# A change to a kernel

A Trainium2 kernel in raw Bass. Each change is traced through the code before it is run; then its result is given, and at the end why.

## The inputs

From the reference program:

~~~python
D_MODEL = 1024
BATCH = 1
SEQ = 1024
DEPTH = 2
GRID_W = 64
CTX_LEN = 256
EPS = 1e-6
ROPE_THETA = 10000.0
Q_BLOCK = 128
MIX_HALF = D_MODEL // 2
A_HEAD_DIM = 64
A_HEADS = MIX_HALF // A_HEAD_DIM
A_KV_HEADS = A_HEADS // 4
A_GROUP = A_HEADS // A_KV_HEADS
B_NOPE_DIM = 64
B_ROPE_DIM = 32
B_V_DIM = 64
B_HEADS = MIX_HALF // B_V_DIM
B_Q_RANK = D_MODEL // 4
B_KV_RANK = D_MODEL // 8
C_WIDTH = MIX_HALF
C_ORDER = 2
C_SHORT_K = 3
C_POS_EMB = 33
C_FILTER_HIDDEN = 64
C_DECAY_TARGET = 1e-2
C_DECAY_FRAC_SHORT = 0.3
C_DECAY_FRAC_LONG = 1.5
D_INNER = MIX_HALF
D_HEAD_DIM = 64
D_HEADS = D_INNER // D_HEAD_DIM
D_GROUPS = 2
D_STATE = 128
D_CONV_K = 3
D_CHUNK = 128
FF_HIDDEN = 4 * D_MODEL
A_SCALE = A_HEAD_DIM ** -0.5
B_SCALE = (B_NOPE_DIM + B_ROPE_DIM) ** -0.5
EVEN_KV_SIZES = (A_KV_HEADS * A_HEAD_DIM, A_KV_HEADS * A_HEAD_DIM, B_KV_RANK, B_ROPE_DIM)
EVEN_Q_SIZES = (A_HEADS * A_HEAD_DIM, B_Q_RANK)
EVEN_KV_COLS = sum(EVEN_KV_SIZES)
ODD_Z = D_INNER
~~~

The reference program's inputs, by name, type and shape:

~~~text
x: float32 [1, 1024, 1024]
c: float32 [1, 1024]
ctx: float32 [1, 256, 1024]
c_ctx: float32 [1024]
ada_w: float32 [2, 1024, 6144]
ada_b: float32 [2, 6144]
norm_g: float32 [2, 4, 1024]
ff_w1: float32 [2, 1024, 4096]
ff_w2: float32 [2, 4096, 1024]
at_w_in: float32 [1, 1024, 1184]
at_w_out: float32 [1, 1024, 1024]
ga_q_norm: float32 [1, 64]
ga_k_norm: float32 [1, 64]
ml_q_norm: float32 [1, 256]
ml_kv_norm: float32 [1, 128]
ml_w_q_up: float32 [1, 256, 768]
ml_w_kv_up: float32 [1, 128, 1024]
lc_w_in: float32 [1, 1024, 3088]
lc_w_out: float32 [1, 1024, 1024]
hy_short_w: float32 [1, 3, 1536]
hy_short_b: float32 [1, 1536]
hy_w1: float32 [1, 33, 64]
hy_b1: float32 [1, 64]
hy_w2: float32 [1, 64, 64]
hy_b2: float32 [1, 64]
hy_w3: float32 [1, 64, 2048]
hy_freq: float32 [1, 64]
hy_skip: float32 [1, 2, 512]
mb_conv_w: float32 [1, 3, 1024]
mb_conv_b: float32 [1, 1024]
mb_a_log: float32 [1, 2, 8]
mb_dt_bias: float32 [1, 2, 8]
mb_d_skip: float32 [1, 8]
mb_norm: float32 [1, 512]
~~~

## The kernel

This version passes the check below. Parts that the changes do not touch are left out, as marked.

~~~python
from contextlib import ExitStack, contextmanager
import math
import numpy as np
import concourse.bass as bass
from concourse import mybir
F32 = mybir.dt.float32
F32R = mybir.dt.float32r
ACT = mybir.ActivationFunctionType
ALU = mybir.AluOpType
AX = mybir.AxisListType
P = 128
D = 1024
KT = D // P
LAT, CTX = 1024, 256
TOK = LAT + CTX
CHUNKS = [(0, 512), (512, 512), (1024, 256)]
STREAMS = [(0, LAT), (LAT, CTX)]
# ... lines 18 to 21 left out
BANK = 512
# ... lines 23 to 28 left out
SQUARES_AT = 5
SHIFT_A, SCALE_A, GATE_A, SHIFT_M, SCALE_M, GATE_M = range(6)
# ... lines 31 to 38 left out
STAGES = []
def tile(nc, mem, name, shape, side="left", dtype=F32):
    return mem.enter_context(nc.sbuf_tensor(name, shape, dtype, side=side, allow_name_mangling=True))
def tile_r(nc, mem, name, shape, side="left"):
    return tile(nc, mem, name, shape, side, F32R)
@contextmanager
def stage(nc, names):
    STAGES.append(names)
    sems = [nc.alloc_semaphore(f"{n}_{len(STAGES)}") for n in names.split()]
    with ExitStack() as mem:
        yield mem, sems
    nc.clear_and_free_semaphores(sems)
    nc.all_engine_barrier(sem_only=True)
# ... lines 52 to 60 left out
            def _(sp):
                for dst, src in ((g.vec, d["vec"]), (g.ident, d["ident"]), (g.ones, d["ones"]), (g.cond, d["cond"])):
                    sp.dma_start(dst[:], src).then_inc(loaded, 16)
            @block.scalar
            def _(act):
                act.wait_ge(loaded, 64)
                act.activation(g.cond[:], g.cond[:], ACT.Silu).then_inc(cond_ready, 1)
            @block.vector
            def _(dve):
                dve.memset(g.eps[:], EPS).then_inc(gain_ready, 1)
                dve.wait_ge(loaded, 64)
                dve.tensor_scalar(vec(g, "gain_q"), vec(g, "gain_q"), A_SCALE, None, ALU.mult).then_inc(gain_ready, 1)
ADA_PIECES = 6 * D // BANK
def fold_gains(g, dve, layer, folded):
    for n, part in enumerate((SCALE_A, GATE_A, SCALE_M, GATE_M)):
        gains = vec(g, "norm_g", (layer * 4 + n) * 16, 16)
        now = g.mod[:, layer, part].rearrange("p k s -> p (k s)")
        if part in (SCALE_A, SCALE_M):
# ... lines 79 to 81 left out
def adaln_0(nc, g, d):
    SLOTS, PIECES, GROUPS = 4, ADA_PIECES, 4
    PART = BANK // P
    with stage(nc, "w_in0 w_in1 w_in2 w_in3 sel_in product read_out turned biased folded") as (mem, sems):
# ... lines 86 to 89 left out
        src = d["ada_w"]
# ... lines 91 to 94 left out
            def _(sp):
                sp.dma_start(sel[:], d["group_selector"]).then_inc(sel_in, 16)
                for s in range(SLOTS):
                    sp.dma_start(w[:, s], src[s]).then_inc(w_in[s], 16)
                with sp.Fori(1, PIECES // SLOTS) as i:
                    for s in range(SLOTS):
                        sp.wait_ge(product, (i - 1) * SLOTS + (s + 1))
                        sp.dma_start(w[:, s], src[bass.ds(i * SLOTS + s, 1)].rearrange("a p k n -> p (a k) n")).then_inc(w_in[s], 16)
# ... lines 103 to 121 left out
            def _(act):
                act.sem_inc(read_out, SLOTS)
                with act.Fori(0, PIECES // SLOTS) as i:
                    for s in range(SLOTS):
                        act.wait_ge(product, i * SLOTS + (s + 1))
                        act.activation(rows[:, s, :], g.ps[:, s, :], ACT.Copy).then_inc(read_out, 1)
            @block.vector
            def _(dve):
                dve.wait_ge(turned, PIECES)
                flat = g.mod[:, 0].rearrange("p a k s -> p (a k s)")
                dve.tensor_tensor(flat, acc, vec(g, "ada_b", 0, WIDTH), ALU.add).then_inc(biased, 1)
                dve.wait_ge(biased, 1)
                fold_gains(g, dve, 0, folded)
class Adaln1:
# ... lines 136 to 138 left out
        self.sel_in, self.made, self.copied, self.turned, self.biased, self.folded = sems[4:]
# ... lines 140 to 142 left out
        self.src, self.sel_src = d["ada_w"], d["group_selector"]
        self.bank = g.ps[:, 7, :]
# ... lines 145 to 152 left out
    def multiply(self, pe, i):
# ... lines 154 to 159 left out
        for half in range(2):
# ... lines 161 to 163 left out
        mm.then_inc(self.made, 1)
    def copy(self, act, i):
        if not 0 <= i < ADA_PIECES:
            return
        act.wait_ge(self.made, i + 1)
        if i >= 1:
            act.wait_ge(self.turned, i)
        act.activation(self.rows[:], self.bank, ACT.Copy).then_inc(self.copied, 1)
# ... lines 172 to 180 left out
    def bias(self, dve, i):
        if not 0 <= i < ADA_PIECES:
            return
        flat = self.g.mod[:, 1].rearrange("p a k s -> p (a k s)")
        dve.wait_ge(self.turned, i + 1)
        dve.tensor_tensor(flat[:, 8 * i:8 * i + 8], self.bank[:, 0:8], vec(self.g, "ada_b", 8 * (ADA_PIECES + i), 8), ALU.add).then_inc(self.biased, 1)
# ... lines 187 to 189 left out
def load(nc, pairs):
    with stage(nc, "loaded") as (mem, (loaded,)):
        with nc.Block() as block:
            @block.sync
            def _(sp):
                n = 0
                for dst, src in pairs:
                    for k in range(src.shape[1]):
                        sp.dma_start(dst[:, k, :], src[:, k, :]).then_inc(loaded, 16)
                        n += 1
                sp.wait_ge(loaded, 16 * n)
def chunks_of(tokens):
    return [(a, n) for a, n in CHUNKS if a < tokens]
def norm_modulate(nc, g, x_src, layer, scale_part, shift_part, tokens):
    streams = [(a, n) for a, n in STREAMS if a < tokens]
    with stage(nc, "x_in squared square_used logged rstd scaled shifted") as (mem, (x_in, squared, square_used, logged, rstd, scaled, shifted)):
        x = tile(nc, mem, "x", [P, KT, tokens])
        sq = tile(nc, mem, "norm_sq", [P, 2, tokens])
        rs = tile(nc, mem, "norm_rs", [P, tokens])
        total = g.ps[:, 0:3, :].rearrange("p b n -> p (b n)")[:, 0:tokens]
        with nc.Block() as block:
            @block.sync
            def _(sp):
                for k in range(KT):
                    sp.dma_start(x[:, k, :], x_src[:, k, 0:tokens]).then_inc(x_in, 16)
            @block.scalar
            def _(act):
                act.preload_act_table_set("natural_log_exp_and_others")
                act.wait_ge(x_in, 16 * KT)
                for k in range(KT):
                    if k >= 2:
                        act.wait_ge(square_used, k - 1)
                    act.activation(sq[:, k % 2, :], x[:, k, 0:tokens], ACT.Square).then_inc(squared, 1)
                act.wait_ge(square_used, KT)
                act.activation(rs[:], total, ACT.Ln, bias=g.eps[:], scale=1.0 / D).then_inc(logged, 1)
                act.wait_ge(logged, 1)
                act.activation(rs[:], rs[:], ACT.Exp, scale=-0.5).then_inc(rstd, 1)
                for k in range(KT):
                    act.wait_ge(scaled, len(streams) * (k + 1))
                    for s, (a, n) in enumerate(streams):
                        act.activation(g.h[:, k, a:a + n], g.h[:, k, a:a + n], ACT.Identity,
                                       bias=g.mod[:, layer, shift_part, k, s:s + 1]).then_inc(shifted, 1)
            @block.tensor
            def _(pe):
                for k in range(KT):
                    pe.wait_ge(squared, k + 1)
                    for a, n in chunks_of(tokens):
                        mm = pe.matmul(total[:, a:a + n], g.ones[:], sq[:, k % 2, a:a + n], start=(k == 0), stop=(k == KT - 1))
                    mm.then_inc(square_used, 1)
            @block.vector
            def _(dve):
                dve.wait_ge(rstd, 1)
                for k in range(KT):
                    for s, (a, n) in enumerate(streams):
# ... lines 244 to 389 stand in the diff
        self.product, self.after = product, after
        self.raw = tile(nc, mem, "w_raw", [P, 2, *shape])
        self.high, self.low = tile_r(nc, mem, "w_high", [P, 2, *shape]), tile_r(nc, mem, "w_low", [P, 2, *shape])
        self.pieces = len(after)
    def load(self, sp, t, src):
        if t >= 2:
            sp.wait_ge(self.split, t - 1)
        sp.dma_start(self.raw[:, t % 2], src).then_inc(self.raw_in[t % 2], 16)
    def round_piece(self, act, t):
# ... lines 399 to 403 left out
        act.activation(self.high[:, t % 2], self.raw[:, t % 2], ACT.Copy).then_inc(self.rounded, 1)
    def split_piece(self, dve, t):
        if t >= self.pieces:
            return
        dve.wait_ge(self.rounded, t + 1)
        dve.tensor_tensor(self.low[:, t % 2], self.raw[:, t % 2], self.high[:, t % 2], ALU.subtract).then_inc(self.split, 1)
    def product_of(self, pe, out, t, high, low, a, n):
        w_high, w_low = self.high[:, t % 2], self.low[:, t % 2]
        for k in range(KT):
            for i, (x, y) in enumerate(((w_high, high), (w_high, low), (w_low, high))):
                mm = pe.matmul(out, x[:, k, :], y[:, k, a:a + n], start=(k == 0 and i == 0), stop=(k == KT - 1 and i == 2))
        return mm
def mlp(nc, g, out, high, low, w, tokens):
    EIGHTHS, PIECES, HT, BANKS = 8, 8, 4, 4
    spans = chunks_of(tokens)
    C = len(spans)
    UP, DOWN = HT * C, 2 * HT * C
    ALL = UP + DOWN
    names = "w_in0 w_in1 w_rounded w_split product up_free down_free rectified squared rounded hid_split cleared"
    with stage(nc, names) as (mem, sems):
        w_in, (w_rounded, w_split, product, up_free, down_free, rectified, squared, rounded, hid_split, cleared) = sems[:2], sems[2:]
# ... lines 425 to 427 left out
        relu, square = tile(nc, mem, "hid_relu", [P, 2, BANK]), tile(nc, mem, "hid_square", [P, 2, BANK])
        def products_before(e, j):
            done = (j + 1) * C if j < HT else UP + (j + 1 - HT) * 2 * C
            return e * ALL + done
        with nc.Block() as block:
# ... lines 433 to 446 left out
            def _(pe):
                with pe.Fori(0, EIGHTHS) as e:
                    for j in range(PIECES):
                        pe.wait_ge(w_split, e * PIECES + (j + 1))
                        wh, wl = w_hi[:, j % 2], w_lo[:, j % 2]
                        if j < HT:
                            for c, (a, n) in enumerate(spans):
# ... lines 454 to 460 left out
                        else:
                            for half in range(2):
                                for c, (a, n) in enumerate(spans):
                                    u = ((j - HT) * 2 + half) * C + c
                                    pe.wait_ge(down_free, e * DOWN + (u + 1))
                                    if u < C:
                                        pe.wait_ge(hid_split, e * UP + ((HT - 1) * C + c + 1))
# ... lines 468 to 536 left out
def project_attention(nc, g, d, sc):
    TILES = 5
    units = [(t, a, n) for t in range(TILES) for a, n in CHUNKS]
    U = len(units)
    C = len(CHUNKS)
    names = "w_in tabs_in product raw_out squared meaned logged rstd normed rotated halves roped stored0 stored1"
    names += " ada_in0 ada_in1 ada_in2 ada_in3 sel_in made copied turned biased folded"
    with stage(nc, names) as (mem, sems):
        w_in, tabs_in, product, raw_out, squared, meaned, logged, rstd, normed, rotated, halves, roped = sems[:12]
# ... lines 546 to 550 left out
        raw, sq, rs, nrm, t1, t2, res = (tile(nc, mem, f"a_{x}", [P, 2, BANK]) for x in ("raw", "sq", "rs", "nrm", "t1", "t2", "res"))
# ... lines 552 to 649 left out
    with stage(nc, names) as (mem, sems):
# ... lines 651 to 658 left out
        sq = tile(nc, mem, "b_sq", [P, 3, BANK])
        raw = tile(nc, mem, "b_raw", [P, 3, BANK])
        rs = tile(nc, mem, "b_rs", [P, 2, BANK])
# ... lines 662 to 667 left out
        with nc.Block() as block:
# ... lines 669 to 685 left out
            def _(pe):
# ... lines 687 to 692 left out
                def mean(v):
# ... lines 694 to 697 left out
                    first = last_of[v] + 1 - len(groups[gi][0])
# ... lines 699 to 726 left out
            def _(act):
# ... lines 728 to 732 left out
                def root(v):
                    gi, a, n = gunits[v]
                    act.wait_ge(meaned, v + 1)
                    if v >= 2:
                        act.wait_ge(normed, last_of[v - 2] + 1)
                    act.activation(rs[:, v % 2, 0:n], g.ps[:, 6 + v % 2, 0:n], ACT.Ln, bias=g.eps[:], scale=1.0 / groups[gi][3]).then_inc(logged, 1)
                    act.wait_ge(logged, v + 1)
                    act.activation(rs[:, v % 2, 0:n], rs[:, v % 2, 0:n], ACT.Exp, scale=-0.5).then_inc(rstd, 1)
# ... lines 741 to 778 left out
    U = len(units)
# ... lines 780 to 863 left out
def attention(nc, g, sc, out):
    PAIRS = 4
    QB = 256
    steps = [(b, h, t) for b in range(TOK // QB) for h in range(2) for t in range(2)]
    S, B = len(steps), TOK // QB
# ... lines 869 to 890 left out
    for kind in range(2):
        rows = slice(0, (P, B_DK)[kind])
        items = (((0, 0), (0, 1), (1, 0)), ((0, 0), (0, 1), (1, 0), (1, 1)))[kind]
        I = len(items)
        COPIES = (2, 1)[kind]
        names = "raw_in0 raw_in1 v_in0 v_in1 rounded split scores maxed exped inverse probs filled emptied"
        with stage(nc, names) as (mem, sems):
# ... lines 898 to 905 left out
            neg_max, total, inv = (tile(nc, mem, f"row_{x}", [P, 4]) for x in ("max", "sum", "inv"))
            def source(pair, item):
                which, h = item
# ... lines 909 to 915 left out
            with nc.Block() as block:
# ... lines 917 to 935 left out
                def _(pe):
# ... lines 937 to 955 left out
                    def turn(x):
                        first = keys_of(block_of(x))[0]
# ... lines 958 to 1055 left out
def project_out(nc, g, src, w, out, tokens):
    PIECES, BANKS = KT, 4
    spans = chunks_of(tokens)
    C = len(spans)
    units = [(t, a, n) for t in range(PIECES) for a, n in spans]
    U = len(units)
    total = g.ps[:, SQUARES_AT:SQUARES_AT + 3, :].rearrange("p b n -> p (b n)")
    high, low = g.high, g.low
    with stage(nc, "raw_in0 raw_in1 w_rounded w_split src_rounded src_split product copied squared square_used") as (mem, sems):
        w_sems, (src_rounded, src_split, product, copied, squared, square_used) = sems[:4], sems[4:]
        ring = WeightRing(nc, mem, w_sems, product, [C * (t + 1) for t in range(PIECES)])
        sq = tile(nc, mem, "out_square", [P, 2, BANK])
        with nc.Block() as block:
            @block.sync
            def _(sp):
                for t in range(PIECES):
                    ring.load(sp, t, w[t])
            @block.tensor
            def _(pe):
                def add_squares(u):
                    t, a, n = units[u]
                    pe.wait_ge(squared, u + 1)
                    pe.matmul(total[:, a:a + n], g.ones[:], sq[:, u % 2, 0:n], start=(t == 0), stop=(t == PIECES - 1)).then_inc(square_used, 1)
# ... lines 1079 to 1113 left out
            def _(dve):
                ring.split_piece(dve, 0)
                for k in range(KT):
                    dve.wait_ge(src_rounded, k + 1)
                    dve.tensor_tensor(low[:, k, 0:tokens], src[:, k, 0:tokens], high[:, k, 0:tokens], ALU.subtract).then_inc(src_split, 1)
                for t in range(1, PIECES):
                    ring.split_piece(dve, t)
def project_mamba(nc, g, d, high, low, xbc, gate, dt, adt):
# ... lines 1122 to 1124 left out
    U, C = len(units), len(CHUNKS)
# ... lines 1126 to 1147 left out
            def _(sp):
                sp.dma_start(wdt[:], d["w_dt"]).then_inc(w_dt, 16)
                for t in range(TILES + Z_TILES):
                    ring.load(sp, t, d["w_xbc"][t] if t < TILES else d["w_z"][t - TILES])
# ... lines 1152 to 1257 left out
def scan_states(nc, g, d, xbc, gate, dt, adt, out):
    CH, H, HD, G = P, 8, 64, 2
# ... lines 1260 to 1263 left out
    U = len(units)
# ... lines 1265 to 1276 left out
            def _(sp):
                sp.dma_start(tri[:], d["triangles"]).then_inc(tri_in, 16)
                sp.wait_ge(tri_in, 16)
            @block.tensor
            def _(pe):
                for i, (c, kind) in enumerate(jobs):
                    if i >= 4:
                        pe.wait_ge(read_out, i - 3)
                    for t in range(4 if kind == 0 else 2):
                        mm = pe.transpose(g.ps[:, i % 4, t * P:(t + 1) * P], xbc[:, 4 * kind + t, c * CH:(c + 1) * CH], g.ident[:])
                    mm.then_inc(turned, 1)
            @block.scalar
            def _(act):
                for i, (c, kind) in enumerate(jobs):
                    act.wait_ge(turned, i + 1)
                    dst = xt[:, c, :] if kind == 0 else bt[:, c, :]
                    act.activation(dst, g.ps[:, i % 4, 0:dst.shape[1]], ACT.Copy).then_inc(read_out, 1)
# ... lines 1294 to 1469 left out
def gate_norm(nc, g, xbc, gate, y, out):
    T = 4
    with stage(nc, "skipped gated squared square_used logged rstd normed") as (mem, (skipped, gated, squared, square_used, logged, rstd, normed)):
        sq = tile(nc, mem, "norm_sq", [P, 2, LAT])
        rs = tile(nc, mem, "norm_rs", [P, LAT])
        total = g.ps[:, 0:2, :].rearrange("p b n -> p (b n)")
        with nc.Block() as block:
            @block.vector
            def _(dve):
                for t in range(T):
                    dve.scalar_tensor_tensor(out=y[:, t, :], in0=xbc[:, t, 0:LAT], scalar=vec(g, "d_skip", t), in1=y[:, t, :], op0=ALU.mult, op1=ALU.add).then_inc(skipped, 1)
                    dve.wait_ge(skipped, t + 1)
                    dve.tensor_tensor(y[:, t, :], y[:, t, :], gate[:, t, :], ALU.mult).then_inc(gated, 1)
                dve.wait_ge(rstd, 1)
                for t in range(T):
                    dve.scalar_tensor_tensor(out=out[:, t, 0:LAT], in0=y[:, t, :], scalar=vec(g, "mb_norm", t), in1=rs[:], op0=ALU.mult, op1=ALU.mult).then_inc(normed, 1)
            @block.scalar
            def _(act):
                act.preload_act_table_set("natural_log_exp_and_others")
                for t in range(T):
                    act.wait_ge(gated, t + 1)
                    if t >= 2:
                        act.wait_ge(square_used, t - 1)
                    act.activation(sq[:, t % 2, :], y[:, t, :], ACT.Square).then_inc(squared, 1)
                act.wait_ge(square_used, T)
                act.activation(rs[:], total, ACT.Ln, bias=g.eps[:], scale=1.0 / (T * P)).then_inc(logged, 1)
                act.wait_ge(logged, 1)
                act.activation(rs[:], rs[:], ACT.Exp, scale=-0.5).then_inc(rstd, 1)
            @block.tensor
            def _(pe):
                for t in range(T):
                    pe.wait_ge(squared, t + 1)
                    for a, n in CHUNKS[:2]:
                        mm = pe.matmul(total[:, a:a + n], g.ones[:], sq[:, t % 2, a:a + n], start=(t == 0), stop=(t == T - 1))
                    mm.then_inc(square_used, 1)
FOLD = LAT // 2
FT = FOLD // P
W_HY = 512
PARTS = [("cos_even", "sum", True), ("sin_even", "diff", False), ("cos_odd", "diff", False), ("sin_odd", "sum", True)]
# ... lines 1509 to 1512 left out
def hyena_spectra(nc, g, d, spectra):
    ORD = 2
    HID = 64
    with stage(nc, "loaded product biased reduced sines flipped zeroed") as (mem, (loaded, product, biased, reduced, sines, flipped, zeroed)):
# ... lines 1517 to 1522 left out
        with nc.Block() as block:
            @block.sync
            def _(sp):
                sp.dma_start(w1[0:33, :], d["hy_w1"]).then_inc(loaded, 16)
                sp.dma_start(w2[rows, :], d["hy_w2"]).then_inc(loaded, 16)
                sp.dma_start(zt[0:33, :], d["positions"]).then_inc(loaded, 16)
            @block.tensor
            def _(pe):
                pe.wait_ge(loaded, 48)
                for layer in range(2):
                    for c in range(2):
                        if layer:
                            pe.wait_ge(sines, 1)
                        w, src, kk = ((w1, zt, 33), (w2, h1, HID))[layer]
                        mm = pe.matmul(g.ps[rows, 2 * layer + c, :], w[0:kk, :], src[0:kk, c * BANK:(c + 1) * BANK], start=True, stop=True)
                    mm.then_inc(product, 1)
# ... lines 1539 to 1565 left out
            def _(act):
                for layer in range(2):
                    act.wait_ge(reduced, 6 * (layer + 1))
                    act.activation((h1, h2)[layer][rows, 0:LAT], ang[rows, :], ACT.Sin).then_inc(sines, 1)
    names = "loaded tabs_in taps row_taps weighed row_weighed paired row_paired folded product read_out halved stored0 stored1 stored2"
    with stage(nc, names) as (mem, sems):
# ... lines 1572 to 1588 left out
        with nc.Block() as block:
# ... lines 1590 to 1609 left out
            def _(pe):
# ... lines 1611 to 1627 left out
                def spectrum(o, n):
# ... lines 1629 to 1635 left out
                    bank = 5 + e % 3
                    if n < 4 * FT:
                        i, q = divmod(n, 4)
                        part, fold, middle = PARTS[q]
# ... lines 1640 to 1698 left out
def project_hyena(nc, g, d, high, low, u3):
    TILES, BANKS = 12, 8
    units = [(t, a, n) for t in range(TILES) for a, n in CHUNKS[:2]]
    C = 2
# ... lines 1703 to 1709 left out
            def _(sp):
                for t in range(TILES + 3):
                    if t < TILES:
                        ring.load(sp, t, d["w_hy"][t])
                    if t >= 3:
                        v = t - 3
                        sp.wait_ge(conv, v + 1)
                        sp.dma_start(u3[:, v, :], res[:, v % 2, :]).then_inc(stored[v % 2], 16)
                for s in range(2):
                    sp.wait_ge(stored[s], 16 * (TILES // 2))
            @block.tensor
            def _(pe):
                for u, (t, a, n) in enumerate(units):
                    if u % C == 0:
                        pe.wait_ge(ring.split, t + 1)
                    if u >= BANKS:
                        pe.wait_ge(raw_out, u - BANKS + 1)
                    ring.product_of(pe, g.ps[:, u % BANKS, 0:n], t, high, low, a, n).then_inc(product, 1)
            @block.scalar
            def _(act):
                ring.round_piece(act, 0)
                act.wait_ge(padded, 1)
                for u, (t, a, n) in enumerate(units):
                    if u % C == 0:
                        ring.round_piece(act, t + 1)
                    act.wait_ge(product, u + 1)
                    if t >= 2 and u % C == 0:
                        act.wait_ge(conv, t - 1)
                    act.activation(raw[:, t % 2, 1 + a:1 + a + n], g.ps[:, u % BANKS, 0:n], ACT.Copy).then_inc(raw_out, 1)
# ... lines 1739 to 1753 left out
def long_convs(nc, g, d, spectra, u3_src, u3):
# ... lines 1755 to 1757 left out
    with stage(nc, names) as (mem, sems):
# ... lines 1759 to 1775 left out
        with nc.Block() as block:
# ... lines 1777 to 1795 left out
            def _(pe):
                n_turn = 0
                for o in range(ORD):
# ... lines 1799 to 1807 left out
                    for ct in range(CT):
                        src = z[:, ct, FOLD:FOLD + 1]
# ... lines 1810 to 1815 left out
                    for parity in range(2):
                        for i in range(FT):
                            w = o * 2 * FT + n
                            for kind in range(2):
                                q = 2 * parity + kind
                                part, src, middle_counts = PARTS[q]
                                bank = 3 + 2 * (n % 2) + kind
# ... lines 1823 to 1878 left out
            def _(dve):
                def fold_tile(src, ct):
                    x = src[:, ct, :]
                    head, tail = x[:, 1:FOLD], x[:, LAT - 1:FOLD:-1]
                    dve.tensor_tensor(fold[:, 0, ct, 1:FOLD], head, tail, ALU.add).then_inc(first_copied, 1)
                    dve.tensor_tensor(fold[:, 1, ct, 1:FOLD], head, tail, ALU.subtract).then_inc(first_copied, 1)
# ... lines 1885 to 1889 left out
                for o in range(ORD):
                    n = 0
                    for parity in range(2):
                        for i in range(FT):
# ... lines 1894 to 1905 left out
                            dve.tensor_tensor(yv[:, 2 * parity, i, :], pr[:, 0, :], pr[:, 1, :], ALU.subtract).then_inc(combined, 1)
                            dve.tensor_tensor(yv[:, 2 * parity + 1, i, :], pr[:, 2, :], pr[:, 3, :], ALU.add).then_inc(combined, 1)
# ... lines 1908 to 1914 left out
                    for ct in range(CT):
# ... lines 1916 to 1921 left out
                        dve.tensor_tensor(t[:, 0:FOLD], sym[:, v % 2, 0:FOLD], g.ps[:, b_bank, :], ALU.add).then_inc(times, 1)
                        dve.tensor_copy(t[:, FOLD:FOLD + 1], sym[:, v % 2, FOLD:FOLD + 1]).then_inc(middle, 1)
                        dve.tensor_tensor(t[:, LAT - 1:FOLD:-1], sym[:, v % 2, 1:FOLD], g.ps[:, b_bank, 1:FOLD], ALU.subtract).then_inc(mirrored, 1)
# ... lines 1925 to 1927 left out
                        prev = z[:, ct, :]
                        if o:
                            dve.wait_ge(gated, ct + 1)
                        dve.scalar_tensor_tensor(out=t, in0=prev, scalar=vec(g, "skip", 4 * o + ct), in1=t, op0=ALU.mult, op1=ALU.add).then_inc(skipped, 1)
                        dve.wait_ge(skipped, v + 1)
                        dve.tensor_tensor(z[:, ct, :], t, u3[:, CT * (o + 1) + ct, :], ALU.mult).then_inc(gated, 1)
                        if o == 0:
                            dve.wait_ge(gated, v + 1)
# ... lines 1936 to 1942 stand in the diff
        def sb(name, shape):
            return tile(nc, mem, name, shape)
        g.ps = mem.enter_context(nc.psum_tensor("psum", [P, 8, BANK], F32))
        g.vec = sb("small_vectors", [P, NVEC])
        g.ident = sb("identity", [P, P])
        g.ones = sb("all_ones", [P, P])
        g.cond = sb("conditioning", [P, KT, 32])
        g.mod = sb("modulation", [P, 2, 6, KT, 2])
        g.eps = sb("epsilon", [P, 1])
        sc = Globals()
        def scratch(name, shape):
            return nc.dram_tensor(name, shape, F32, kind="Internal").ap()
        sc.qk_a = scratch("scratch_qk_a", [5, P, TOK])
        sc.v_a = scratch("scratch_v_a", [P, KTILES, P])
        sc.q_b = scratch("scratch_q_b", [B_HEADS, B_DK, TOK])
        sc.k_b = scratch("scratch_k_b", [B_HEADS, B_DK, TOK])
        sc.v_b = scratch("scratch_v_b", [P, KTILES, B_HEADS * B_V])
        sc.x = scratch("scratch_x", [P, KT, TOK])
        sc.u3 = scratch("scratch_hyena", [P, 12, LAT])
        sc.y = scratch("scratch_ssd", [P, 4, LAT])
        sc.h = scratch("scratch_spectra", [2, 16, P, W_HY])
# ... lines 1964 to 1972 stand in the diff
        project_attention(nc, g, d, sc)
    with ExitStack() as attended:
        mixed = tile(nc, attended, "mixed", [P, KT, TOK], "right")
        attention(nc, g, sc, mixed)
# ... lines 1977 to 1990 stand in the diff
        xbc = tile(nc, memory, "xbc", [P, 8, TOK], "right")
        gate = tile(nc, memory, "gate", [P, 4, LAT], "right")
        dt, adt = tile(nc, memory, "dt", [P, KTILES, 16], "right"), tile(nc, memory, "adt", [P, KTILES, 16], "right")
        project_mamba(nc, g, d, g.high, g.low, xbc, gate, dt, adt)
        g.parts_memory.close()
        with ExitStack() as tokens_first:
            ssd = Globals()
# ... lines 1998 to 2004 stand in the diff
        spectra.alt_row = tile(nc, memory, "alternate_row", [1, FOLD])
        spectra.alt_col = tile(nc, memory, "alternate_column", [P, 1])
        with ExitStack() as features:
            spectra.h2 = tile(nc, features, "hy_h2", [P, LAT + 1])
            spectra.h2r = tile(nc, features, "hy_h2_flipped", [P, FOLD])
            spectra.h2b = tile(nc, features, "hy_h2_behind", [P, P])
            hyena_spectra(nc, g, d, spectra)
# ... lines 2012 to 2028 stand in the diff
            def _(sp):
                sp.dma_start(dst, src[:]).then_inc(stored, 16)
                sp.wait_ge(stored, 16)
def feature_tiles(v):
    return np.ascontiguousarray(v.reshape(-1, P).T)
def k_major(w):
    return w.reshape(-1, P, w.shape[1]).transpose(1, 0, 2)
def pieces(w, width=256):
    kk = k_major(w)
    return np.ascontiguousarray(kk.reshape(P, kk.shape[1], -1, width).transpose(2, 0, 1, 3))
def rope_tables():
# ... lines 2040 to 2046 left out
    for tag, first, rot, heads in (("a", 0, A_DIM, 2), ("b", B_NOPE, B_ROPE, 1)):
        ang, half = angles(rot), rot // 2
        cos, sin, swap = np.ones((P, TOK), np.float32), np.zeros((P, TOK), np.float32), np.zeros((P, P), np.float32)
        for h in range(heads):
            at = first + h * rot
            for part, sign in ((0, -1), (1, 1)):
                r = np.arange(at + part * half, at + (part + 1) * half)
                cos[r, :LAT] = np.cos(ang)
                sin[r, :LAT] = sign * np.sin(ang)
                swap[r + (half if part == 0 else -half), r] = 1
        a[f"cos_{tag}"], a[f"sin_{tag}"], a[f"swap_{tag}"] = cos, sin, swap
    a["by_head"] = np.kron(np.eye(2), np.ones((A_DIM, A_DIM))).astype(np.float32)
# ... lines 2059 to 2083 left out
def lay_out(i):
    a = {}
    tokens = np.concatenate([i["x"][0], i["ctx"][0]], axis=0)
    a["x"] = np.ascontiguousarray(tokens.T.reshape(KT, P, TOK).transpose(1, 0, 2))
# ... lines 2088 to 2099 left out
    k_a, v_a, low, key, q_a, q_low = np.split(w, np.cumsum([128, 128, 128, 32, 512]), axis=1)
# ... lines 2101 to 2153 left out
~~~

## The check

Each version is built for the chip and then run in the instruction-level simulator with its race detector on. The run must end, and the outputs must be finite and agree with the reference within bounds. A version can fail by a data race, a semaphore race, a deadlock, NaN or inf, wrong values, a read of memory that it has not written, or a refusal by the build. The simulator fills memory that was never written with NaN and refuses most reads of bytes that still belong to an earlier tile.

## Change 1, to the kernel above

~~~diff
--- before.py
+++ after.py
@@ -244,146 +244,122 @@
                         dve.scalar_tensor_tensor(out=g.h[:, k, a:a + n], in0=x[:, k, a:a + n],
                                                  scalar=g.mod[:, layer, scale_part, k, s:s + 1], in1=rs[:, a:a + n],
                                                  op0=ALU.mult, op1=ALU.mult).then_inc(scaled, 1)
-def residual(nc, g, x_src, x_dst, out, layer, gate_part, tokens):
-    with stage(nc, "x_in x_stored squared square_used logged rstd gated added") as (mem, (x_in, x_stored, squared, square_used, logged, rstd, gated, added)):
+def residual_norm(nc, g, x_src, x_dst, out, gate, norm, tokens, squares_made=False):
+    spans = chunks_of(tokens)
+    C = len(spans)
+    stream = [0 if a < LAT else 1 for a, n in spans]
+    names = ("x_in0 x_in1 x_in2 x_stored squared_1 used_1 logged_1 rstd_1 gated added_even added_odd squared_2 used_2 logged_2 rstd_2 "
+             "scaled rounded split")
+    with stage(nc, names) as (mem, sems):
+        x_in = sems[:C]
+        (x_stored, squared_1, used_1, logged_1, rstd_1, gated, added_even, added_odd, squared_2, used_2, logged_2, rstd_2,
+         scaled, rounded, split) = sems[3:]
+        added = (added_even, added_odd)
         x = tile(nc, mem, "x", [P, KT, tokens])
-        sq = tile(nc, mem, "norm_sq", [P, 2, tokens])
-        rs = tile(nc, mem, "norm_rs", [P, tokens])
-        total = g.ps[:, 0:3, :].rearrange("p b n -> p (b n)")[:, 0:tokens]
+        sq_1, sq_2, t = (tile(nc, mem, f"norm_{name}", [P, 2, BANK]) for name in ("square_out", "square_x", "scaled"))
+        rs_1, rs_2 = tile(nc, mem, "rstd_out", [P, tokens]), tile(nc, mem, "rstd_x", [P, tokens])
+        mod = lambda which, part, k, c: g.mod[:, which[0], part, k, stream[c]:stream[c] + 1]
+        def in_turn(first, second, third):
+            for c in range(C + 2):
+                if c < C:
+                    first(c)
+                if norm and 0 <= c - 1 < C:
+                    second(c - 1)
+                if norm and 0 <= c - 2 < C:
+                    third(c - 2)
         with nc.Block() as block:
             @block.sync
             def _(sp):
-                for k in range(KT):
-                    sp.dma_start(x[:, k, :], x_src[:, k, 0:tokens]).then_inc(x_in, 16)
-                for k in range(KT):
-                    sp.wait_ge(added, k + 1)
-                    sp.dma_start(x_dst[:, k, 0:tokens], x[:, k, :]).then_inc(x_stored, 16)
-                sp.wait_ge(x_stored, 16 * KT)
+                for c, (a, n) in enumerate(spans):
+                    sp.dma_start(x[:, :, a:a + n], x_src[:, :, a:a + n]).then_inc(x_in[c], 16)
+                for c, (a, n) in enumerate(spans):
+                    for half in range(2):
+                        sp.wait_ge(added[half], (c + 1) * KT // 2)
+                    sp.dma_start(x_dst[:, :, a:a + n], x[:, :, a:a + n]).then_inc(x_stored, 16)
+                sp.wait_ge(x_stored, 16 * C)
             @block.scalar
             def _(act):
                 act.preload_act_table_set("natural_log_exp_and_others")
-                for k in range(KT):
-                    if k >= 2:
-                        act.wait_ge(square_used, k - 1)
-                    act.activation(sq[:, k % 2, :], out[:, k, 0:tokens], ACT.Square).then_inc(squared, 1)
-                act.wait_ge(square_used, KT)
-                act.activation(rs[:], total, ACT.Ln, bias=g.eps[:], scale=1.0 / D).then_inc(logged, 1)
-                act.wait_ge(logged, 1)
-                act.activation(rs[:], rs[:], ACT.Exp, scale=-0.5).then_inc(rstd, 1)
+                def root(c, used, bank, rs, logged, rstd, needed):
+                    a, n = spans[c]
+                    if needed:
+                        act.wait_ge(used, (c + 1) * KT)
+                    act.activation(rs[:, a:a + n], g.ps[:, bank + c, 0:n], ACT.Ln, bias=g.eps[:], scale=1.0 / D).then_inc(logged, 1)
+                    act.wait_ge(logged, c + 1)
+                    act.activation(rs[:, a:a + n], rs[:, a:a + n], ACT.Exp, scale=-0.5).then_inc(rstd, 1)
+                def of_out(c):
+                    a, n = spans[c]
+                    if not squares_made:
+                        for k in range(KT):
+                            q = c * KT + k
+                            if q >= 2:
+                                act.wait_ge(used_1, q - 1)
+                            act.activation(sq_1[:, q % 2, 0:n], out[:, k, a:a + n], ACT.Square).then_inc(squared_1, 1)
+                    root(c, used_1, SQUARES_AT, rs_1, logged_1, rstd_1, not squares_made)
+                def of_x(c):
+                    a, n = spans[c]
+                    for k in range(KT):
+                        q = c * KT + k
+                        act.wait_ge(added[k % 2], q // 2 + 1)
+                        if q >= 2:
+                            act.wait_ge(used_2, q - 1)
+                        act.activation(sq_2[:, q % 2, 0:n], x[:, k, a:a + n], ACT.Square).then_inc(squared_2, 1)
+                    root(c, used_2, 0, rs_2, logged_2, rstd_2, True)
+                def shift(c):
+                    a, n = spans[c]
+                    for k in range(KT):
+                        q = c * KT + k
+                        act.wait_ge(scaled, q + 1)
+                        act.activation(g.high[:, k, a:a + n], t[:, q % 2, 0:n], ACT.Identity, bias=mod(norm, norm[2], k, c)).then_inc(rounded, 1)
+                in_turn(of_out, of_x, shift)
             @block.tensor
             def _(pe):
-                for k in range(KT):
-                    pe.wait_ge(squared, k + 1)
-                    for a, n in chunks_of(tokens):
-                        mm = pe.matmul(total[:, a:a + n], g.ones[:], sq[:, k % 2, a:a + n], start=(k == 0), stop=(k == KT - 1))
-                    mm.then_inc(square_used, 1)
+                def add_squares(c, squared, used, sq, bank):
+                    a, n = spans[c]
+                    for k in range(KT):
+                        q = c * KT + k
+                        pe.wait_ge(squared, q + 1)
+                        pe.matmul(g.ps[:, bank + c, 0:n], g.ones[:], sq[:, q % 2, 0:n], start=(k == 0), stop=(k == KT - 1)).then_inc(used, 1)
+                def of_out(c):
+                    if not squares_made:
+                        add_squares(c, squared_1, used_1, sq_1, SQUARES_AT)
+                in_turn(of_out, lambda c: add_squares(c, squared_2, used_2, sq_2, 0), lambda c: None)
+            @block.gpsimd
+            def _(pool):
+                for c, (a, n) in enumerate(spans):
+                    pool.wait_ge(x_in[c], 16)
+                    for k in range(1, KT, 2):
+                        pool.wait_ge(gated, c * KT + k + 1)
+                        pool.tensor_tensor(x[:, k, a:a + n], x[:, k, a:a + n], out[:, k, a:a + n], ALU.add).then_inc(added_odd, 1)
             @block.vector
             def _(dve):
-                dve.wait_ge(rstd, 1)
-                dve.wait_ge(x_in, 16 * KT)
-                n_gated = 0
-                for k in range(KT):
-                    for s, (a, n) in enumerate(STREAMS):
-                        if a >= tokens:
-                            continue
-                        dve.scalar_tensor_tensor(out=out[:, k, a:a + n], in0=out[:, k, a:a + n],
-                                                 scalar=g.mod[:, layer, gate_part, k, s:s + 1], in1=rs[:, a:a + n],
-                                                 op0=ALU.mult, op1=ALU.mult).then_inc(gated, 1)
-                        n_gated += 1
-                    dve.wait_ge(gated, n_gated)
-                    dve.tensor_tensor(x[:, k, 0:tokens], x[:, k, 0:tokens], out[:, k, 0:tokens], ALU.add).then_inc(added, 1)
-def residual_norm_split(nc, g, x_src, x_dst, out, gate, norm, tokens, high, low, squares_made=False):
-    streams = [(a, n) for a, n in STREAMS if a < tokens]
-    S = len(streams)
-    spans = chunks_of(tokens)
-    names = "x_in x_stored squared square_used logged rstd gated added_even added_odd scaled rounded split"
-    with stage(nc, names) as (mem, sems):
-        x_in, x_stored, squared, square_used, logged, rstd, gated, added_even, added_odd, scaled, rounded, split = sems
-        added = (added_even, added_odd)
-        x = tile(nc, mem, "x", [P, KT, tokens])
-        sq = tile(nc, mem, "norm_sq", [P, 2, tokens])
-        t = tile(nc, mem, "norm_scaled", [P, 2, tokens])
-        rs = tile(nc, mem, "norm_rs", [P, tokens])
-        totals = [g.ps[:, b:b + 3, :].rearrange("p b n -> p (b n)")[:, 0:tokens] for b in (SQUARES_AT, 0)]
-        made = KT if squares_made else 0
-        mod = lambda which, part, k, s: g.mod[:, which[0], part, k, s:s + 1]
-        with nc.Block() as block:
-            @block.sync
-            def _(sp):
-                for k in range(KT):
-                    sp.dma_start(x[:, k, :], x_src[:, k, 0:tokens]).then_inc(x_in, 16)
-                for k in range(KT):
-                    sp.wait_ge(added[k % 2], k // 2 + 1)
-                    sp.dma_start(x_dst[:, k, 0:tokens], x[:, k, :]).then_inc(x_stored, 16)
-                sp.wait_ge(x_stored, 16 * KT)
-            @block.scalar
-            def _(act):
-                act.preload_act_table_set("natural_log_exp_and_others")
-                for i in range(2):
+                def add(c):
+                    a, n = spans[c]
+                    dve.wait_ge(x_in[c], 16)
+                    dve.wait_ge(rstd_1, c + 1)
                     for k in range(KT):
-                        q = i * KT + k - made
-                        if q < 0:
-                            continue
-                        if i == 1:
-                            act.wait_ge(added[k % 2], k // 2 + 1)
-                        if q >= 2:
-                            act.wait_ge(square_used, q - 1)
-                        src = out[:, k, 0:tokens] if i == 0 else x[:, k, :]
-                        act.activation(sq[:, q % 2, :], src, ACT.Square).then_inc(squared, 1)
-                    if (i + 1) * KT > made:
-                        act.wait_ge(square_used, (i + 1) * KT - made)
-                    act.activation(rs[:], totals[i], ACT.Ln, bias=g.eps[:], scale=1.0 / D).then_inc(logged, 1)
-                    act.wait_ge(logged, i + 1)
-                    act.activation(rs[:], rs[:], ACT.Exp, scale=-0.5).then_inc(rstd, 1)
-                for k in range(KT):
-                    for s, (a, n) in enumerate(streams):
-                        act.wait_ge(scaled, S * k + s + 1)
-                        act.activation(high[:, k, a:a + n], t[:, k % 2, a:a + n], ACT.Identity, bias=mod(norm, norm[2], k, s)).then_inc(rounded, 1)
-            @block.tensor
-            def _(pe):
-                for q in range(2 * KT - made):
-                    i, k = divmod(q + made, KT)
-                    pe.wait_ge(squared, q + 1)
-                    for a, n in spans:
-                        mm = pe.matmul(totals[i][:, a:a + n], g.ones[:], sq[:, q % 2, a:a + n], start=(k == 0), stop=(k == KT - 1))
-                    mm.then_inc(square_used, 1)
-            @block.gpsimd
-            def _(pool):
-                pool.wait_ge(x_in, 16 * KT)
-                for k in range(1, KT, 2):
-                    pool.wait_ge(gated, S * (k + 1))
-                    pool.tensor_tensor(x[:, k, :], x[:, k, :], out[:, k, 0:tokens], ALU.add).then_inc(added_odd, 1)
-            @block.vector
-            def _(dve):
-                dve.wait_ge(x_in, 16 * KT)
-                dve.wait_ge(rstd, 1)
-                for k in range(KT + 1):
-                    if k < KT:
-                        for s, (a, n) in enumerate(streams):
-                            dve.scalar_tensor_tensor(out=out[:, k, a:a + n], in0=out[:, k, a:a + n], scalar=mod(gate, gate[1], k, s),
-                                                     in1=rs[:, a:a + n], op0=ALU.mult, op1=ALU.mult).then_inc(gated, 1)
-                    if k % 2:
-                        v = k - 1
-                        dve.wait_ge(gated, S * (v + 1))
-                        dve.tensor_tensor(x[:, v, :], x[:, v, :], out[:, v, 0:tokens], ALU.add).then_inc(added_even, 1)
-                dve.wait_ge(rstd, 2)
-                for k in range(KT + 1):
-                    if k < KT:
-                        for s, (a, n) in enumerate(streams):
-                            if k >= 2:
-                                dve.wait_ge(split, S * (k - 2) + s + 1)
-                            if k < 2:
-                                dve.wait_ge(added[k % 2], k // 2 + 1)
-                            else:
-                                dve.wait_ge(added[k % 2], KT // 2)
-                            dve.scalar_tensor_tensor(out=t[:, k % 2, a:a + n], in0=x[:, k, a:a + n], scalar=mod(norm, norm[1], k, s),
-                                                     in1=rs[:, a:a + n], op0=ALU.mult, op1=ALU.mult).then_inc(scaled, 1)
-                    if k >= 1:
-                        v = k - 1
-                        for s, (a, n) in enumerate(streams):
-                            dve.wait_ge(rounded, S * v + s + 1)
-                            dve.scalar_tensor_tensor(out=low[:, v, a:a + n], in0=t[:, v % 2, a:a + n], scalar=mod(norm, norm[2], v, s),
-                                                     in1=high[:, v, a:a + n], op0=ALU.add, op1=ALU.subtract).then_inc(split, 1)
+                        q = c * KT + k
+                        dve.scalar_tensor_tensor(out=out[:, k, a:a + n], in0=out[:, k, a:a + n], scalar=mod(gate, gate[1], k, c),
+                                                 in1=rs_1[:, a:a + n], op0=ALU.mult, op1=ALU.mult).then_inc(gated, 1)
+                        if k % 2:
+                            dve.wait_ge(gated, q)
+                            dve.tensor_tensor(x[:, k - 1, a:a + n], x[:, k - 1, a:a + n], out[:, k - 1, a:a + n], ALU.add).then_inc(added_even, 1)
+                def split_norm(c):
+                    a, n = spans[c]
+                    dve.wait_ge(rstd_2, c + 1)
+                    for k in range(KT + 1):
+                        q = c * KT + k
+                        if k < KT:
+                            if q >= 2:
+                                dve.wait_ge(split, q - 1)
+                            dve.scalar_tensor_tensor(out=t[:, q % 2, 0:n], in0=x[:, k, a:a + n], scalar=mod(norm, norm[1], k, c),
+                                                     in1=rs_2[:, a:a + n], op0=ALU.mult, op1=ALU.mult).then_inc(scaled, 1)
+                        if k >= 1:
+                            v = k - 1
+                            dve.wait_ge(rounded, q)
+                            dve.scalar_tensor_tensor(out=g.low[:, v, a:a + n], in0=t[:, (q - 1) % 2, 0:n], scalar=mod(norm, norm[2], v, c),
+                                                     in1=g.high[:, v, a:a + n], op0=ALU.add, op1=ALU.subtract).then_inc(split, 1)
+                in_turn(add, lambda c: None, split_norm)
 class WeightRing:
     def __init__(self, nc, mem, sems, product, after, shape=(KT, P)):
         self.raw_in, (self.rounded, self.split) = sems[:2], sems[2:]
@@ -1936,7 +1912,7 @@
                             if ct == 0:
                                 dve.wait_ge(mid_turned, 1)
                             fold_tile(z, ct)
-def build_program(nc, d):
+def build_program(nc, d, debug=None):
     g = Globals()
     STAGES.clear()
     with ExitStack() as mem:
@@ -1964,9 +1940,11 @@
         sc.last = scratch("scratch_last", [2, W_HY])
         load_constants(nc, g, d)
         adaln_0(nc, g, d)
-        layer_0(nc, g, d, sc)
-        layer_1(nc, g, d, sc)
-def layer_0(nc, g, d, sc):
+        layer_0(nc, g, d, sc, debug)
+        if debug in ("l0a", "l0"):
+            return
+        layer_1(nc, g, d, sc, debug)
+def layer_0(nc, g, d, sc, debug):
     with ExitStack() as sc.mem:
         g.h = tile(nc, sc.mem, "h", [P, KT, TOK])
         norm_modulate(nc, g, d["x"], 0, SCALE_A, SHIFT_A, TOK)
@@ -1977,14 +1955,16 @@
         allocate_parts(nc, g, TOK)
         out = tile(nc, g.out_memory, "out", [P, KT, TOK])
         project_out(nc, g, mixed, d["w_out0"], out, TOK)
-    residual_norm_split(nc, g, d["x"], sc.x, out, (0, GATE_A), (0, SCALE_M, SHIFT_M), TOK, g.high, g.low, True)
+    residual_norm(nc, g, d["x"], d["dbg"] if debug == "l0a" else sc.x, out, (0, GATE_A), (0, SCALE_M, SHIFT_M), TOK, True)
+    if debug == "l0a":
+        return
     mlp(nc, g, out, g.high, g.low, d["ff_w"][0], TOK)
-    residual_norm_split(nc, g, sc.x, sc.x, out, (0, GATE_M), (1, SCALE_A, SHIFT_A), TOK, g.high, g.low)
+    residual_norm(nc, g, sc.x, d["dbg"] if debug == "l0" else sc.x, out, (0, GATE_M), (1, SCALE_A, SHIFT_A), TOK)
     g.out_memory.close()
 def allocate_parts(nc, g, tokens, side="left"):
     g.parts_memory, g.out_memory = ExitStack(), ExitStack()
     g.high, g.low = tile_r(nc, g.parts_memory, "h_high", [P, KT, tokens], side), tile_r(nc, g.parts_memory, "h_low", [P, KT, tokens], side)
-def layer_1(nc, g, d, sc):
+def layer_1(nc, g, d, sc, debug):
     with ExitStack() as memory:
         project_hyena(nc, g, d, g.high, g.low, sc.u3)
         y = tile(nc, memory, "ssd_out", [P, 4, LAT], "right")
@@ -1998,7 +1978,7 @@
             ssd.mem, ssd.y = tokens_first, y
             scan_states(nc, g, d, xbc, gate, dt, adt, ssd)
         gate_norm(nc, g, xbc, gate, y, y)
-        store(nc, y, sc.y)
+        dump(nc, y, sc.y)
     spectra = Globals()
     spectra.h, spectra.last = sc.h, sc.last
     with ExitStack() as memory:
@@ -2012,17 +1992,21 @@
         memory_left = ExitStack()
         u3 = tile(nc, memory_left, "hyena_parts", [P, 12, LAT])
         long_convs(nc, g, d, spectra, sc.u3, u3)
+        if debug == "yh":
+            return dump(nc, u3[:, 0:4, :], d["dbg"])
         mixed = u3[:, 0:KT, :]
         load(nc, [(mixed[:, 4:KT, :], sc.y)])
         out = tile(nc, memory, "out", [P, KT, LAT], "right")
         allocate_parts(nc, g, LAT, "right")
         project_out(nc, g, mixed, d["w_out1"], out, LAT)
         memory_left.close()
-        residual_norm_split(nc, g, sc.x, sc.x, out, (1, GATE_A), (1, SCALE_M, SHIFT_M), LAT, g.high, g.low, True)
+        residual_norm(nc, g, sc.x, d["dbg"] if debug == "l1a" else sc.x, out, (1, GATE_A), (1, SCALE_M, SHIFT_M), LAT, True)
+        if debug == "l1a":
+            return
         mlp(nc, g, out, g.high, g.low, d["ff_w"][1], LAT)
         g.parts_memory.close()
-        residual(nc, g, sc.x, d["out"], out, 1, GATE_M, LAT)
-def store(nc, src, dst):
+        residual_norm(nc, g, sc.x, d["dbg"] if debug else d["out"], out, (1, GATE_M), None, LAT)
+def dump(nc, src, dst):
     with stage(nc, "stored") as (mem, (stored,)):
         with nc.Block() as block:
             @block.sync
~~~

### Trace

1. Hunks in order.
- `residual` and `residual_norm_split` go. `residual_norm` replaces both: 18 semaphores, tiles `x`, `sq_1`, `sq_2`, `t`, `rs_1`, `rs_2`, PSUM banks 5+c and 0+c, work ordered by token chunk through `in_turn`.
- `build_program`, `layer_0` and `layer_1` gain `debug`, with early returns.
- Four call sites now call `residual_norm`. `store` is renamed `dump`.
- The last call passes `norm=None` and `d["out"]`.

2. Unpacking. The names are x_in0, x_in1, x_in2, then 15 more, from x_stored to split. `sems[3:]` is unpacked into x_stored, squared_1, used_1, logged_1, rstd_1, gated, added_even, added_odd (8), squared_2, used_2, logged_2, rstd_2 (12), scaled, rounded, split (15), in the same order as the string. With tokens=1280, C=3. With 1024, C=2 and x_in2 is never used, which leaves the other names in place.

3. Loads and stores. Each chunk has its own DMA semaphore, and `wait_ge(x_in[c], 16)` asks for the full count. This meets the Trainium skill's DMA page, which says only the full 16 means landed. The store of chunk c waits `added[half] >= (c+1)*KT//2`: 4, 8, 12. Each chunk makes four even adds (k=1,3,5,7 add k-1) and four odd ones on the pool, so the counts match. Does a store to `sc.x` overtake a load from `sc.x` in the second call? Store 0 touches columns 0..511. Load 0 of those columns was waited by both adders before the increments. Loads 1 and 2 read columns 512 on, which are disjoint bytes. The final wait is 16*C, the sum of all stores.

4. DVE `add`. For c=0: k=0 gates, making gated 1. At k=1, gated becomes 2, then `wait_ge(gated, q)` with q=1 proves k=0 complete before `out[:,0]` is read. In the middle, c=1, k=3: q=11, and entry k=2 is the 11th increment. Last, c=2, k=7: q=23, and k=6 is the 23rd. The pool waits c*8+k+1, so 2 for c=0, k=1 and 24 for c=2, k=7, exactly its own entry. DVE adds into even k and the pool into odd k, so `x` bytes do not meet. The pool operands are all SBUF, so the PSUM ban is not touched. Each lane uses its own partition, so the cross-core warning for Pool does not apply.

5. The in-place write of `out` by `add(c)`. Can ACT still be squaring that chunk? `add` waits rstd_1 >= c+1. ACT's root for c follows `used_1 >= (c+1)*8`, which follows all eight squares being consumed. With squares_made, ACT reads no `out` at all. Closed by `dve.wait_ge(rstd_1, c + 1)`.

6. Square rings. ACT at q>=2 waits used >= q-1. Slot q%2 was last read by matmul q-2, whose increment is number q-1. At q=2 that is 1, at q=8 it is 7 and at q=23 it is 22. Each ring has its own tile and semaphores, so the two passes cannot meet each other's counts. PE waits squared >= q+1, with one matmul and one increment per q.

7. PSUM. Pass one uses banks 5, 6, 7; pass two uses 0, 1, 2. Each output is at most 512 fp32, one bank. Start at k=0 and stop at k=7 make one group per bank, completed before another opens. ACT reads bank 5+c only after used_1 reaches 8(c+1), and PE then moves to other banks, so no PE write meets an ACT read in one bank. With squares_made, `project_out` wrote `total[:, a:a + n]` from bank 5: a=0 is bank 5, a=512 bank 6, a=1024 bank 7, matching `bank + c`. The stage barrier separates the two.

8. Root. Ln into `rs[:, a:a+n]`, wait logged >= c+1, then Exp in place. The three spans are disjoint, and rs_1 and rs_2 are separate tiles, so the first pass's values are not overwritten while DVE still reads them.

9. ACT `of_x`: `added[k % 2] >= q // 2 + 1`. c=0, k=0: 1. c=1, k=3: q=11, needs added_odd 6, being four from chunk 0 plus k=1 and k=3. c=2, k=7: 12. Correct. All needed adds precede the square.

10. Deadlock, C=3. ACT and PE orders are out0; out1, x0; out2, x1, shift0; x2, shift1; shift2. DVE order is add0; add1; add2, split0; split1; split2. ACT x0 needs add0, which needs rstd_1 at 1, already made. out2 needs only matmuls. add2 needs rstd_1 at 3, from out2, itself after x0. x1 needs add1. shift0 needs split0 to begin, which needs add2 and rstd_2 at 1, both available. x2 needs add2, and split1 needs rstd_2 at 2 from x1. split2 needs rstd_2 at 3 from x2, which precedes shift1. Within shift0, scaled 1 comes without any wait on rounded. No cycle. For C=2 the order is out0; out1, x0; x1, shift0; shift1, against add0; add1; split0; split1: again no cycle.

11. Ring `t` in `split_norm`. q=0 and q=1 write slots 0 and 1, then split 0 waits rounded >= 1. q=2 waits split >= 1, so entry 0 has been split, and its ACT read was proved by rounded 1. At k=8 of c=0: q=8, waits rounded >= 8, reads slot 7%2=1, right for v=7. Next chunk, k=0: q=8 waits split >= 7, freeing slot 0 from entry 6. k=1: q=9 writes slot 1, last used by entry 7, and waits split >= 8. The last is q=24, rounded >= 24. ACT makes exactly 24. `g.high` is read after that wait.

12. Does `split_norm` read odd `x` without waiting for the pool? It has no direct wait on added_odd. The chain is pool increment, ACT wait in `of_x`, square, PE matmul, used_2, Exp, `dve.wait_ge(rstd_2, c + 1)`. That covers all eight k of the chunk.

13. Values. `stream` is 0, 0, 1; `which[0]` is the layer and `norm[1]`, `norm[2]` are scale and shift. The old layer, gate and epsilon arguments are kept. With norm None, `in_turn` skips second and third, and SP waits only on adds and on its own stores, which still occur; `d["dbg"]` is evaluated only when debug is set.

14. Space. For TOK: 40960+3*4096+2*5120=63488 bytes against 66560 before. For LAT with parts: 32768+12288+8192=53248, equal to before. The final stage grows by 8192, but `g.parts_memory.close()` has returned 65536.

15. Renames. `store` and the old functions have no remaining printed caller; whether an omitted line calls `store` cannot be seen. The DMA slices of `x` are three-dimensional with partitions in dim 0 and a contiguous last dim, and give far fewer than 65,535 descriptors per engine.

16. Weighing. No count, slot, bank or order was found wrong. The riskiest new access is the read of pool-written odd `x` by DVE in `split_norm`, closed transitively by `dve.wait_ge(rstd_2, c + 1)`; next is the overlapped load and store of `sc.x`, closed by `x_in[c]` and disjoint columns. The forecast is a pass.

Verdict before the run: it passes the check (chance of passing: 93 in 100).

### Result

The version passed the check.

## Why change 1 passed

A near version failed with a semaphore race:

~~~text
SemaphoreRace: Pool (I-10738) waits for semaphore $100 x_in_10 >= 16, which can be met by SP (I-10530) (incremented it to 16) and also by SP (I-10532) (incremented it to 48): on hardware the wait may pass after either.
~~~

From that version to this one:

~~~diff
--- before.py
+++ after.py
@@ -249,9 +249,10 @@
     C = len(spans)
     stream = [0 if a < LAT else 1 for a, n in spans]
-    names = ("x_in x_stored squared_1 used_1 logged_1 rstd_1 gated added_even added_odd squared_2 used_2 logged_2 rstd_2 "
+    names = ("x_in0 x_in1 x_in2 x_stored squared_1 used_1 logged_1 rstd_1 gated added_even added_odd squared_2 used_2 logged_2 rstd_2 "
              "scaled rounded split")
     with stage(nc, names) as (mem, sems):
-        (x_in, x_stored, squared_1, used_1, logged_1, rstd_1, gated, added_even, added_odd, squared_2, used_2, logged_2, rstd_2,
-         scaled, rounded, split) = sems
+        x_in = sems[:C]
+        (x_stored, squared_1, used_1, logged_1, rstd_1, gated, added_even, added_odd, squared_2, used_2, logged_2, rstd_2,
+         scaled, rounded, split) = sems[3:]
         added = (added_even, added_odd)
         x = tile(nc, mem, "x", [P, KT, tokens])
@@ -270,6 +271,6 @@
             @block.sync
             def _(sp):
-                for a, n in spans:
-                    sp.dma_start(x[:, :, a:a + n], x_src[:, :, a:a + n]).then_inc(x_in, 16)
+                for c, (a, n) in enumerate(spans):
+                    sp.dma_start(x[:, :, a:a + n], x_src[:, :, a:a + n]).then_inc(x_in[c], 16)
                 for c, (a, n) in enumerate(spans):
                     for half in range(2):
@@ -327,5 +328,5 @@
             def _(pool):
                 for c, (a, n) in enumerate(spans):
-                    pool.wait_ge(x_in, 16 * (c + 1))
+                    pool.wait_ge(x_in[c], 16)
                     for k in range(1, KT, 2):
                         pool.wait_ge(gated, c * KT + k + 1)
@@ -335,5 +336,5 @@
                 def add(c):
                     a, n = spans[c]
-                    dve.wait_ge(x_in, 16 * (c + 1))
+                    dve.wait_ge(x_in[c], 16)
                     dve.wait_ge(rstd_1, c + 1)
                     for k in range(KT):
~~~

The easiest break was the arrival of `x`. The chunk loads are issued back to back, three when `tokens` is 1280.

The near version let all of them increment one `x_in`, and Pool and DVE waited for `16 * (c + 1)`. Its message names Pool's wait for `x_in_10 >= 16`. SP I-10530 can meet that wait by bringing the count to 16, and so can I-10532, shown incrementing it to 48. The value 16 therefore does not say which chunk landed, and Pool could add into columns whose load is still in flight.

The deciding rule is in the message and also in the Trainium skill's DMA page. That page says completion is not FIFO per issuing engine, and that engine increments of two in-flight DMAs sharing one semaphore can fill the earlier count.

Here `.then_inc(x_in[c], 16)` gives each load its own semaphore. Both `pool.wait_ge(x_in[c], 16)` and `dve.wait_ge(x_in[c], 16)` ask for its full and only count. The store's wait is sound on a shared `x_stored`, because `sp.wait_ge(x_stored, 16 * C)` asks for the total of all increments.

The near message names only the Pool wait. The DVE wait had the same form, so it was likely exposed too.

On a chip. No chip run of this version is shown, and a pass in the simulator leaves that open.

The trace in hindsight. The forecast was right. Step 3 decided it: a semaphore per chunk, with the full 16 awaited. It cites only the full-count rule and leaves unsaid why one shared semaphore would fail. Step 16 ranks the DVE read of odd `x` first and the `x_in[c]` loads only next, though the near version broke at the loads.



The pass settles, for the simulator, the transitive ordering in step 12, the absence of deadlock in step 10 and the space fit in step 14. Step 15 rests partly on left-out lines for callers of `store`; the build raised no complaint.

To carry over. When a load is split into several DMAs in flight and consumers start on the first part, check that each partial wait has a semaphore of its own; a shared one is sound only when the wait asks for the total of all of them, or when each increment it does not count is ordered after the wait or after the increments it counts.
